# A change to a kernel

A Trainium2 kernel in Tile. Each change is traced through the code before it is run; then its result is given, and at the end why.

## The inputs

From the reference program:

~~~python
D_MODEL = 2048
BATCH = 1
SEQ = 512
DEPTH = 2
DEC_BATCH = 1
DEC_SEQ = 64
PAST_LEN = 1024
CHUNK = 64
N_EVEN = (DEPTH + 1) // 2
N_ODD = DEPTH // 2
SB_HEAD_DIM = 64
SB_HEADS = D_MODEL // 128
SB_WIDTH = SB_HEADS * SB_HEAD_DIM
SB_QBLOCK = 128
SSD_HEAD_DIM = 64
SSD_WIDTH = D_MODEL
SSD_HEADS = SSD_WIDTH // SSD_HEAD_DIM
SSD_GROUPS = 4
SSD_STATE = 128
SSD_CONV = 4
SSD_CONV_DIM = SSD_WIDTH + 2 * SSD_GROUPS * SSD_STATE
SSD_CHUNK = 64
CA_HEAD_DIM = 64
CA_WIDTH = D_MODEL
CA_HEADS = CA_WIDTH // CA_HEAD_DIM
CA_LEFT_CHUNKS = 8
CA_REL_CLIP = 128
DEEPNORM_ALPHA = (2 * DEPTH) ** 0.25
DEEPNORM_BETA = (8 * DEPTH) ** -0.25
LN_EPS = 1e-5
RMS_EPS = 1e-5
L0_SIZES = (SB_WIDTH, SB_WIDTH, SB_WIDTH, SB_WIDTH, SSD_WIDTH, SSD_CONV_DIM, SSD_HEADS)
L0_SPLITS = tuple(sum(L0_SIZES[:i + 1]) for i in range(len(L0_SIZES) - 1))
L0_IN = sum(L0_SIZES)
L0_MIX = SB_WIDTH + SSD_WIDTH
L1_IN = 4 * CA_WIDTH
kernel_name = 'hybrid_streaming_encoder_step'
~~~

The reference program's inputs, by name, type and shape:

~~~text
x_prompt: float32 [1, 512, 2048]
x_sample: float32 [1, 64, 2048]
cache_sb_k: float32 [1, 1, 1024, 16, 64]
cache_sb_v: float32 [1, 1, 1024, 16, 64]
state_ssm: float32 [1, 1, 32, 64, 128]
state_conv: float32 [1, 1, 3, 3072]
cache_band_k: float32 [1, 1, 512, 32, 64]
cache_band_v: float32 [1, 1, 512, 32, 64]
even_w_in: float32 [1, 2048, 9248]
even_conv_w: float32 [1, 4, 3072]
even_conv_b: float32 [1, 3072]
even_dt_bias: float32 [1, 32]
even_a_log: float32 [1, 32]
even_d_skip: float32 [1, 32]
even_norm_w: float32 [1, 2048]
even_w_out: float32 [1, 3072, 2048]
even_ln_g: float32 [1, 2048]
even_ln_b: float32 [1, 2048]
odd_w_in: float32 [1, 2048, 8192]
odd_rel_bias: float32 [1, 32, 257]
odd_w_out: float32 [1, 2048, 2048]
odd_ln_g: float32 [1, 2048]
odd_ln_b: float32 [1, 2048]
~~~

## The kernel

This version passes the check below. Parts that the changes do not touch are left out, as marked.

~~~python
from contextlib import ExitStack
import concourse.bass as bass
import concourse.tile as tile
from concourse import mybir
from concourse._compat import with_exitstack
F32 = mybir.dt.float32
F32R = mybir.dt.float32r
AF = mybir.ActivationFunctionType
ALU = mybir.AluOpType
PSUM = bass.MemoryType.PSUM
DRAM = bass.MemoryType.DRAM
P = 128
TP, TS = 512, 64
T = TP + TS
HALF = T // 2
CUT = 416
NK = 16
NPAIR_SB, NPAIR_CA = 8, 16
NG = 4
ALPHA = 4 ** 0.25
EPS = 1e-5
D = 2048
NEG = -1e30
NHALF = 3
C_ID, C_ONE, C_SBM = 0, 128, 256
NCONST = 576
# ... lines 27 to 30 left out
NVEC = 219
def bcast(ap, dims):
    return bass.AP(tensor=ap.tensor, offset=ap.offset, ap=[list(ap.ap[0])] + [list(x) for x in dims])
@with_exitstack
def encoder(ctx: ExitStack, tc: tile.TileContext, a):
    nc = tc.nc
    mm = nc.tensor.matmul
    act = nc.scalar.activation
    tt = nc.vector.tensor_tensor
    stt = nc.vector.scalar_tensor_tensor
    ts = nc.vector.tensor_scalar
    load = nc.sync.dma_start
    store = nc.sync.dma_start
    nc.scalar.preload_act_table_set("natural_log_exp_and_others")
    def pool(name, **kw):
        return tc.alloc_tile_pool(name=name, reuse_waits="tile", **kw)
    dram = ctx.enter_context(tc.tile_pool(name="scr", bufs=1, space=DRAM))
    cpool = pool("const", bufs=1, side="left")
    wpool = pool("w", bufs=3, side="left")
    pj = ctx.enter_context(tc.tile_pool(name="pj", bufs=2, space=PSUM))
    cst = cpool.tile([P, NCONST], F32, name="cst")
    vec = cpool.tile([P, NVEC], F32, name="vec")
# ... lines 53 to 57 left out
    o_scr0 = dram.tile([24, P, T], F32, name="o_scr0")
    o_scr1 = dram.tile([16, P, T], F32, name="o_scr1")
    y_scr = dram.tile([NK, P, T], F32, name="y_scr")
    def split(pl, src, shape, tag, bufs=None, scale=None):
        kw = {} if bufs is None else {"bufs": bufs}
        hi = pl.tile(shape, F32R, tag=tag + "h", name=tag + "h", **kw)
        lo = pl.tile(shape, F32R, tag=tag + "l", name=tag + "l", **kw)
        act(hi, src, AF.Copy)
        tt(lo, src, hi.bitcast(F32), ALU.subtract)
        return hi, lo
    def fetch(w, m, u):
        raw = wpool.tile([P, 1024], F32, tag="raw", name="raw", bufs=2)
        load(raw, w[m, u])
        return raw
    def parts(cut):
        return (slice(0, cut), slice(cut, T)), slice(512 - cut, 512 - cut + T)
    def product(w, m, nu, hi, lo, raws=(), seq=False):
        ps = pj.tile([P, 1024], F32, tag="pj", name="pj")
        ws = []
        for u in range(nu):
            ws.append(split(wpool, raws[u] if u < len(raws) else fetch(w, m, u), [P, 1024], "w"))
            if not seq:
                terms(ps, ws[u], u, hi, lo, (0, 1), u == 0, u == nu - 1)
        if seq:
            for h in range(2):
                for u in range(nu):
                    terms(ps, ws[u], u, hi, lo, (h,), u == 0, u == nu - 1)
        return ps[:, parts(HALF)[1]]
    def terms(ps, wu, u, hi, lo, halves, first, last, cut=HALF):
        wh, wl = wu
        toks, at = parts(cut)
        for k in range(8):
            c = slice(k * P, (k + 1) * P)
            for i, (st, mv) in enumerate(((wh, hi), (wh, lo), (wl, hi))):
                for h in halves:
                    v = toks[h]
                    mm(ps[:, at.start + v.start:at.start + v.stop], st[:, c], mv[u * 8 + k][:, v],
                       start=(first and k == 0 and i == 0), stop=(last and k == 7 and i == 2))
    def silu(pl, src, dst, n, tag):
        t = pl.tile([P, 580], F32, tag=tag, name=tag, bufs=2)[:, :n]
        act(t, src, AF.Abs)
        act(t, t, AF.Exp, scale=-1.0)
        act(t, t, AF.Ln, bias=one1)
        stt(t, src, 0.0, t, ALU.min, ALU.subtract)
        act(t, t, AF.Exp)
        tt(dst, src, t, ALU.mult)
    xp = pool("x0", bufs=1, side="right")
    xq = pool("xr", bufs=8, side="left")
    xh, xl, raws = [], [], []
    for k in range(NK):
        if k in (0, 6):
            raws.append(fetch(a["w_dt"], 0, k // 6))
        raw = xq.tile([P, T], F32, tag="xr", name="xr")
# ... lines 111 to 118 left out
    cs2 = s.tile([P, NCONST2], F32, name="cs2")
# ... lines 120 to 122 left out
    cs = s.tile([P, 24, 3], F32, name="cs")
    load(cs, a["cstate"])
    cvo = s.tile([P, 24, 6], F32, name="cvo")
    pd = product(a["w_dt"], 0, 2, xh, xl, raws)
    dtb = vec[:, V_DTB:V_DTB + 1]
    ea = s.tile([P, 1], F32, name="ea")
    act(ea, vec[:, V_AL:V_AL + 1], AF.Exp)
    ab = s.tile([P, T], F32, tag="c1", name="dt_a", bufs=2)
    u_ = s.tile([P, T], F32, tag="c1", name="dt_u", bufs=2)
    act(ab, pd, AF.Abs, bias=dtb)
    act(u_, pd, AF.Identity, bias=dtb)
    act(ab, ab, AF.Exp, scale=-1.0)
    act(ab, ab, AF.Ln, bias=one1)
    dt = se.tile([P, T], F32, tag="cy", name="dt", bufs=2)
    stt(dt, u_, 0.0, ab, ALU.max, ALU.add)
    cum = se.tile([P, T], F32, tag="cy", name="cum", bufs=2)
    ts(ab, dt, ea, -1.0, ALU.mult, ALU.mult)
    nc.vector.tensor_tensor_scan(cum, cs2[:, C_RST:C_RST + T], ab, initial=0.0, op0=ALU.mult, op1=ALU.add)
    cumr = s.tile([P, T], F32R, name="cumr")
    act(cumr, cum, AF.Copy)
    tt(cumr[32:64], cum[32:64], cumr.bitcast(F32)[32:64], ALU.subtract)
    selr = s.tile([P, 32], F32R, name="selr")
    act(selr, cs2[:, C_SEL:C_SEL + 32], AF.Copy)
    cumT = s.tile([P, 5, 32], F32, name="cumT")
    dtT = s.tile([P, 5, 32], F32, name="dtT")
    for src, dst in ((cum, cumT), (dt, dtT)):
        tp = pm.tile([P, 512], F32, tag="t", name="tp")
# ... lines 150 to 154 left out
    pe = pm.tile([P, 512], F32, tag="o", name="pe")
    mm(pe[:, 0:128], cs2[:, C_L127:C_L127 + P], cumT[:, 0:4, :], start=True, stop=True)
    mm(pe[:, 128:160], cs2[0:TS, C_L63:C_L63 + P], cumT[0:TS, 4, :], start=True, stop=True)
    dec = s.tile([P, 5, 32], F32, name="dec")
    act(dec, pe[:, 0:160].rearrange("p (c h) -> p c h", h=32), AF.Exp)
    te = s.tile([P, 5, 32], F32, name="te")
# ... lines 161 to 166 left out
    def conv_tile(m, tag, bufs):
        pz = product(a["w_in0"], 48 + m, 2, xh, xl)
        xc = se.tile([P, 582], F32, tag="xc", name="xc", bufs=2)
# ... lines 170 to 175 left out
        y = se.tile([P, 580], F32, tag="cy", name="cy", bufs=2)
# ... lines 177 to 180 left out
        o = s.tile([P, 580], F32, tag=tag, name=tag, bufs=bufs)
        silu(s, y[:, 0:579], o[:, 0:579], 579, "c1")
        return o
    SMP = 515
    for g in range(NG):
# ... lines 186 to 188 left out
        xdt = s.tile([P, 5, 512], F32, tag="xdt", name="xdt")
        btok = se.tile([P, 5, P], F32, tag="btok", name="btok")
        tb = pm.tile([P, 512], F32, tag="t", name="tb")
# ... lines 192 to 194 left out
        tb = pm.tile([P, 512], F32, tag="t", name="tb")
        nc.tensor.transpose(tb[0:TS, 0:P], bT[:, SMP:SMP + TS], ident)
        act(btok[0:TS, 4, :], tb[0:TS, 0:P], AF.Copy)
        pc = pm.tile([P, 512], F32, tag="o", name="pc")
# ... lines 199 to 201 left out
        cbT = s.tile([P, 4, P], F32, tag="cbT", name="cbT")
        tt(cbT, pc.rearrange("p (c t) -> p c t", t=P), bcast(tri, [[0, 4], [1, P]]), ALU.mult)
        pc = pm.tile([P, 512], F32, tag="o", name="pc")
        mm(pc[0:TS, 0:TS], bT[:, SMP:SMP + TS], cT[:, SMP:SMP + TS], start=True, stop=True)
        cbS = se.tile([TS, TS], F32, tag="cbS", name="cbS")
        tt(cbS, pc[0:TS, 0:TS], tri[0:TS, 0:TS], ALU.mult)
        hs = s.tile([P, 512], F32, tag="hs", name="hs")
        load(hs, a["ssm"][g])
        hin = [None]
        for c in range(5):
            n = P if c < 4 else TS
            t0 = c * P if c < 4 else SMP
            tx = pm.tile([P, 512], F32, tag="t", name="tx")
            for i in range(4):
                nc.tensor.transpose(tx[0:n, i * P:(i + 1) * P], xs[i][:, t0:t0 + n], ident)
            xe = se.tile([P, 512], F32, tag="xe", name="xe", bufs=2)
# ... lines 218 to 220 left out
            pst = pm.tile([P, 512], F32, tag="o", name="pst")
            mm(pst, btok[0:n, c, :], xe[0:n], start=True, stop=True)
            prev = hin[-1] if c < 4 else hs
            if prev is None:
                h = s.tile([P, 512], F32, tag="h", name="h", bufs=4)
                act(h, pst, AF.Copy)
            else:
                h = s.tile([P, 512], F32, tag="h", name="h", bufs=4) if c < 4 else \
                    se.tile([P, 512], F32, tag="xe", name="hso", bufs=2)
# ... lines 230 to 236 left out
        pcs = pm.tile([P, 1024], F32, tag="s", name="pcs")
# ... lines 238 to 242 left out
        wS = s.tile([P, 1024], F32, tag="wk", name="wS", bufs=2)
# ... lines 244 to 251 left out
        ysp = pm.tile([P, 512], F32, tag="t", name="ysp")
# ... lines 253 to 257 left out
        ys = s.tile([P, 256], F32, tag="ys", name="ys")
        act(ys, ysp[:, 0:256], AF.Copy)
        zt = []
        acc = s.tile([P, T], F32, tag="acc", name="acc")
        for i in range(4):
            pz = product(a["w_in0"], 32 + 4 * g + i, 2, xh, xl)
            z = s.tile([P, T], F32, tag="z", name="z", bufs=6)
            silu(s, pz, z, T, "c1")
            zt.append(z)
            pcb = pm.tile([P, 1024], F32, tag="s", name="pcb")
# ... lines 268 to 272 left out
            wt = s.tile([P, 1024], F32, tag="wk", name="wt", bufs=2)
            w4 = wt.rearrange("p (h c t) -> p h c t", h=2, t=P)
            ce = s.tile([P, 2, 384], F32, tag="ce", name="ce")
            tt(w4, p4, bcast(cumT[:, 0, 8 * g + 2 * i:8 * g + 2 * i + 1], [[1, 2], [32, 4], [0, P]]), ALU.subtract)
            act(ce, pcb.rearrange("p (h t) -> p h t", h=2)[:, :, P:TP], AF.Exp)
            ts(wt, wt, 0.0, None, ALU.min)
            act(wt, wt, AF.Exp)
            tt(w4, w4, bcast(cbT[:, 0, 0:1], [[0, 2], [P, 4], [1, P]]), ALU.mult)
            tt(ce, ce, bcast(cT[:, P:TP], [[0, 2], [1, 384]]), ALU.mult)
            py = pm.tile([P, 512], F32, tag="o", name="py")
            for c in range(4):
                for r in range(2):
                    q = slice(64 * r, 64 * r + 64)
                    hc = slice((2 * i + r) * 64, (2 * i + r + 1) * 64)
                    o = py[q, c * P:(c + 1) * P]
                    mm(o, xdt[:, c, hc], w4[:, r, c, :], start=True, stop=(c == 0))
                    if c:
                        mm(o, hin[c][:, hc], ce[:, r, (c - 1) * P:c * P], start=False, stop=True)
            y2 = s.tile([P, T], F32, tag="y2", name="y2", bufs=1)
            dcol = vec[:, V_D + 4 * g + i:V_D + 4 * g + i + 1]
            stt(y2[:, 0:TP], xs[i][:, 0:TP], dcol, py, ALU.mult, ALU.add)
            stt(y2[:, TP:T], xs[i][:, SMP:SMP + TS], dcol, ys[:, i * TS:(i + 1) * TS], ALU.mult, ALU.add)
            tt(z, y2, z, ALU.mult)
            if i == 0:
                act(acc, z, AF.Square)
            else:
                act(y2, z, AF.Square)
                tt(acc, acc, y2, ALU.add)
        prm = pm.tile([P, 1024], F32, tag="s", name="prm")
        for h2 in range(2):
            mm(prm[:, 224 + h2 * HALF:224 + (h2 + 1) * HALF], ones, acc[:, h2 * HALF:(h2 + 1) * HALF],
               start=True, stop=True)
        rst = s.tile([P, T], F32, tag="c1", name="rst", bufs=2)
        act(rst, prm[:, 224:224 + T], AF.Ln, scale=1.0 / 512, bias=eps1)
        act(rst, rst, AF.Exp, scale=-0.5)
        for i in range(4):
            m = 4 * g + i
            stt(zt[i], zt[i], vec[:, V_NW + m:V_NW + m + 1], rst, ALU.mult, ALU.mult)
            store(o_scr0[m], zt[i])
    store(a["o_conv"], cvo)
    s.release()
    se.release()
    pm.release()
    pm = pool("pma", bufs=1, space=PSUM)
    def qk_products(dst, c, kh, kl, qb, n):
        qh, ql = qb
        for i, (x, y) in enumerate(((qh, kh), (qh, kl), (ql, kh))):
            mm(dst, x[:, c, :], y[:, 0:n], start=(i == 0), stop=(i == 2))
    def back(ap):
        st, n = ap.ap[-1]
        return bass.AP(tensor=ap.tensor, offset=ap.offset + st * (n - 1),
                       ap=[list(x) for x in ap.ap[:-1]] + [[-st, n]])
    def heads_in(pe, pl, w, mq, mk, mv, okd, ovd, pr, qb, flipq=False, ready=None):
        pq = ready[0] if ready else product(w, mq, 2, xh, xl)
        qh, ql = qb
        for r in range(2):
            q = slice(64 * r, 64 * r + 64)
            src = pq[q].rearrange("p (c t) -> p c t", t=64)
            if flipq:
                src = back(src)
            act(qh[q, :, q], src, AF.Copy, scale=0.125)
            stt(ql[q, :, q], src, 0.125, qh.bitcast(F32)[q, :, q], ALU.mult, ALU.subtract)
        pk = ready[1] if ready else product(w, mk, 2, xh, xl)
        kf = pe.tile([P, T], F32, tag="kvf", name="kf", bufs=2)
        nc.vector.tensor_copy(kf, pk)
        store(okd[pr], kf)
        kh, kl = split(pl, kf, [P, T], "k", bufs=2)
        pv = product(w, mv, 2, xh, xl)
        vf = pe.tile([P, T], F32, tag="kvf", name="vf", bufs=2)
        nc.vector.tensor_copy(vf, pv)
        store(ovd[pr], vf)
        vt = pl.tile([P, 5, P], F32, tag="vt", name="vt", bufs=2)
        tp = pm.tile([P, 512], F32, tag="o", name="tpv")
        for b in range(4):
            nc.tensor.transpose(tp[:, b * P:(b + 1) * P], vf[:, b * P:(b + 1) * P], ident)
        act(vt[:, 0:4, :], tp.rearrange("p (c n) -> p c n", n=P), AF.Copy)
        tp = pm.tile([P, 512], F32, tag="o", name="tpv")
        nc.tensor.transpose(tp[0:TS, 0:P], vf[:, TP:T], ident)
        act(vt[0:TS, 4, :], tp[0:TS, 0:P], AF.Copy)
        return kh, kl, vt
    flip = [0]
    def evict(dst, src):
        flip[0] ^= 1
        if flip[0]:
            nc.vector.tensor_copy(dst, src)
        else:
            act(dst, src, AF.Copy)
    def transpose_chunk(wsrc, c, wts, flipq=False):
        nb = c // 2 + 1
        tp = pm.tile([P, 512], F32, tag="t", name="tpw")
        for b in range(nb):
            nc.tensor.transpose(tp[:, b * P:(b + 1) * P], wsrc[:, b * P:(b + 1) * P], ident)
        src = tp[:, 0:nb * P].rearrange("p (b h q) -> p b h q", h=2, q=64)
        evict(wts[:, 0:nb, :, 64 * c:64 * c + 64], back(src) if flipq else src)
    def transpose_new(wsrc, dst):
        tp = pm.tile([P, 512], F32, tag="t", name="tpn")
        nc.tensor.transpose(tp[0:TS, 0:P], wsrc, ident)
        evict(dst, tp[0:TS, 0:P])
    def transpose_cached(wsrc, dst):
        tp = pm.tile([P, 512], F32, tag="t", name="tpw")
        for b in range(4):
            nc.tensor.transpose(tp[:, b * P:(b + 1) * P], wsrc[:, b * P:(b + 1) * P], ident)
        evict(dst, tp.rearrange("p (b q) -> p b q", q=P))
    def prompt_pv(wts, vt):
        po = pm.tile([P, 512], F32, tag="o", name="po")
        for b in range(4):
            for r in range(2):
                q = slice(64 * r, 64 * r + 64)
                mm(po[q, b * P:TP], vt[:, b, q], wts[:, b, r, b * P:TP], start=(b == 0), stop=(b == 3))
        return po
    def sample_pv(blocks):
        po = pm.tile([P, 512], F32, tag="t", name="pos")
        for i, (w_, v_) in enumerate(blocks):
            for r in range(2):
                q = slice(64 * r, 64 * r + 64)
                mm(po[q, 0:TS], v_[:, q], w_[:, q], start=(i == 0), stop=(i == len(blocks) - 1))
        return po[:, 0:TS]
    def run_pairs(lt, npair, ndefer, heads, attend, wg, gate0, scr):
        pend = []
        for pr in range(npair):
            st = heads(pr)
            if pr < npair - ndefer:
                pg = product(wg, gate0 + pr, 2, xh, xl)
                gt = lt.tile([P, T], F32, tag="gt", name="gt", bufs=1)
                silu(lt, pg, gt, T, "st")
            else:
                gt = None
            o = attend(pr, st, gt)
            if gt is None:
                pend.append((pr, o))
            else:
                store(scr[pr], o)
        for pr, o in pend:
            pg = product(wg, gate0 + pr, 2, xh, xl)
            gt = lt.tile([P, T], F32, tag="gt", name="gt", bufs=1)
            silu(lt, pg, gt, T, "st")
            tt(o, o, gt, ALU.mult)
            store(scr[pr], o)
    def place(pl, gt, po, get_sample, flipq=False):
        o = pl.tile([P, T], F32, tag="of", name="of", bufs=5)
        if gt is None:
            nc.vector.tensor_copy(o[:, 0:TP], po)
        else:
            tt(o[:, 0:TP], po, gt[:, 0:TP], ALU.mult)
        src = get_sample()
        if flipq:
            src = back(src)
        if gt is None:
            act(o[:, TP:T], src, AF.Copy)
        else:
            tt(o[:, TP:T], src, gt[:, TP:T], ALU.mult)
        return o
    be_ = pool("sbe", bufs=1, side="left")
    be_.tile([P, 384], F32, name="pad")
    b_ = pool("sb", bufs=1, side="left")
    bl_ = pool("sbl", bufs=1, side="left")
    qbs = []
    for i in range(1):
        qb = []
        for nm in ("qh", "ql"):
            t = b_.tile([P, 9, P], F32R, name=f"{nm}{i}")
            nc.gpsimd.memset(t.bitcast(F32), 0.0)
            qb.append(t)
        qbs.append(qb)
    def sb_heads(pr):
        return heads_in(be_, b_, a["w_in0"], pr, 8 + pr, 16 + pr, a["o_sbk"], a["o_sbv"], pr, qbs[pr % len(qbs)])
    def sb_weights(z, n, scans):
        e = b_.tile([P, 512], F32, tag="e", name="e", bufs=3)
        L = b_.tile([P, 512], F32, tag="L", name="L", bufs=3)
        ev, lv = e[:, 0:n], L[:, 0:n]
        act(ev, z, AF.Abs)
        act(ev, ev, AF.Exp, scale=-1.0)
        act(ev, ev, AF.Ln, bias=one1)
        stt(ev, z, 0.0, ev, ALU.max, ALU.add)
        for lo, hi, init, total in scans:
            nc.vector.tensor_tensor_scan(rev(L, lo, hi), ones_row[:, 0:hi - lo], rev(e, lo, hi),
                                         initial=init, op0=ALU.mult, op1=ALU.add)
            if total is not None:
                nc.vector.tensor_copy(total, L[:, lo:lo + 1])
        tt(lv, z, lv, ALU.subtract)
        act(lv, lv, AF.Exp)
        return L
    def rev(t, lo, hi):
        v = t[:, lo:hi]
        return bass.AP(tensor=v.tensor, offset=v.offset + (hi - lo - 1), ap=[list(v.ap[0]), [-1, hi - lo]])
    def sb_attend(pr, st, gt):
        kh, kl, vt = st
        qb = qbs[pr % len(qbs)]
        ckh, ckl = [], []
        for h in range(2):
            ckr = be_.tile([P, 512], F32, tag="ckr", name="ckr", bufs=2)
            load(ckr, a["sbk"][pr, :, 512 * h:512 * h + 512])
            x, y = split(be_, ckr, [P, 512], "ck", bufs=2)
            ckh.append(x)
            ckl.append(y)
        cv = b_.tile([P, 8, P], F32, tag="cv", name="cv")
        load(cv, a["sbv"][pr])
        wts = b_.tile([P, 4, 2, TP], F32, tag="wts", name="wts")
        wss = b_.tile([P, 9, P], F32, tag="wss", name="wss")
        carry = b_.tile([P, 2], F32, tag="carry", name="carry", bufs=2)
        for seg in ((1, 0, 8), (3, 2), "late", "early", (7,), (6,), (5,), (4,)):
            z = pm.tile([P, 512], F32, tag="s", name="z", bufs=2)
            if isinstance(seg, str):
                h = int(seg == "late")
                for i, (x, y) in enumerate(((0, ckh), (0, ckl), (1, ckh))):
                    mm(z, qb[x][:, 8, :], y[h], start=(i == 0), stop=(i == 2))
                w = sb_weights(z, 512, [(0, 512, carry[:, 1 - h:2 - h], carry[:, 1:2] if h else None)])
                transpose_cached(w, wss[:, 4 * h:4 * h + 4, :])
                continue
            scans, at = [], 0
            for c in seg:
                n = P * (c // 2 + 1) if c < 8 else TS
                if c < 8:
                    qk_products(z[:, at:at + n], c, kh, kl, qb, n)
                else:
                    for i, (x, y) in enumerate(((0, kh), (0, kl), (1, kh))):
                        mm(z[:, at:at + n], qb[x][:, 8, :], y[:, TP:T], start=(i == 0), stop=(i == 2))
                scans.append((at, at + n, 0.0, carry[:, 0:1] if c == 8 else None))
                at += n
            if len(seg) == 3:
                tt(z[:, 0:320], z[:, 0:320], cst[:, C_SBM:C_SBM + 320], ALU.add)
            elif len(seg) == 2:
                dv = bcast(z[:, P:P + 1], [[256, 2], [1, P]])
                tt(dv, dv, cst[:, C_SBM:C_SBM + 256].rearrange("p (a b) -> p a b", b=P), ALU.add)
            else:
                dv = z[:, at - P:at]
                tt(dv, dv, cst[:, C_SBM + (1 - seg[0] % 2) * P:C_SBM + (2 - seg[0] % 2) * P], ALU.add)
            w = sb_weights(z[:, 0:at], at, scans)
            for c, (lo, hi, _, _) in zip(seg, scans):
                if c < 8:
                    transpose_chunk(w[:, lo:hi], c, wts)
                else:
                    transpose_new(w[:, lo:hi], wss[0:TS, 8, :])
        return place(bl_, gt, prompt_pv(wts, vt), lambda: sample_pv(
            [(wss[:, b, :], cv[:, b, :]) for b in range(8)] + [(wss[0:TS, 8, :], vt[0:TS, 4, :])]))
    run_pairs(bl_, NPAIR_SB, 4, sb_heads, sb_attend, a["w_in0"], 24, o_scr0[16:24])
    bl_.release()
    b_.release()
    be_.release()
    pm.release()
    xp.release()
    def mix_norm(nk, scr, w, res, gcol, bcol, cut, emit):
# ... lines 515 to 518 left out
        raws = [oa.tile([P, T], F32, name=f"or{k}") for k in range(2)]
        hi, lo = [None] * nk, [None] * nk
        def bring(pl, ks, stage):
            for k in ks:
                hi[k] = pl.tile([P, T], F32R, name=f"oh{k}")
                lo[k] = pl.tile([P, T], F32R, name=f"ol{k}")
                raw = stage[k % len(stage)]
                load(raw, scr[k])
                act(hi[k], raw, AF.Copy)
                tt(lo[k], raw, hi[k].bitcast(F32), ALU.subtract)
        bring(oa, range(3), raws)
        ob = pool("ob", bufs=1, side="left")
        bring(ob, range(3, 8), raws)
        dp = pool("d", bufs=1, side="left")
        s1, s2, cm, mu = (dp.tile([P, T], F32, name=n) for n in ("s1", "s2", "cm", "mu"))
        d = [dp.tile([P, T], F32, name=f"d{m}") for m in range(NK)]
        bring(orr, range(8, nk), d[4:])
        toks, _ = parts(cut)
        def colsum(ps, srcs):
            for i, x in enumerate(srcs):
                mm(ps, ones, x, start=(i == 0), stop=(i == len(srcs) - 1))
        def residual(m, v):
            xr = dp.tile([P, T], F32, tag="xr", name="xr", bufs=2)[:, 0:v.stop - v.start]
            load(xr, res[m][:, v])
            stt(xr, xr, ALPHA, cm[:, v], ALU.mult, ALU.subtract)
            return xr
        def deviation(m, v, xr, ps):
            tt(d[m][:, v], xr, ps, ALU.add)
            sq = dp.tile([P, T], F32, tag="sq", name="sq", bufs=2)[:, 0:v.stop - v.start]
            act(sq, d[m][:, v], AF.Square)
            return sq
        def gather(m, v, sq):
            tt(s1[:, v], (d[0] if m == 1 else s1)[:, v], d[m][:, v], ALU.add)
            tt(s2[:, v], s2[:, v], sq, ALU.add)
        def tiles(n):
            return [pj.tile([P, 1024], F32, tag="pj", name="pj") for m in range(n - 1)] + \
                [pm.tile([P, 1024], F32, tag="x", name="px")]
        at = parts(HALF)[1]
# ... lines 557 to 561 left out
        xr = dp.tile([P, T], F32, tag="xr", name="xr", bufs=2)
        load(xr, res[0])
        stt(d[0], xr, ALPHA, ps[0][:, at], ALU.mult, ALU.add)
        pc = pm.tile([P, 2, 512], F32, tag="s", name="pc")
# ... lines 566 to 576 left out
        for h in range(2):
# ... lines 578 to 590 left out
            ps = pm.tile([P, 2, 512], F32, tag="s", name="cs")
# ... lines 592 to 594 left out
            act(s1[:, v], mu[:, v], AF.Square)
            stt(s2[:, v], ps[:, 1, 0:n], 1.0 / D, s1[:, v], ALU.mult, ALU.subtract)
            act(s2[:, v], s2[:, v], AF.Ln, bias=eps1)
            act(s2[:, v], s2[:, v], AF.Exp, scale=-0.5)
        orr.release()
        emit.prepare()
        for h in range(2):
            v = toks[h]
            for m in range(NK):
                r = d[m][:, v]
                (nc.gpsimd.tensor_tensor if h else tt)(r, r, mu[:, v], ALU.subtract)
                tt(r, r, s2[:, v], ALU.mult)
                act(r, r, AF.Identity, scale=vec[:, gcol + m:gcol + m + 1], bias=vec[:, bcol + m:bcol + m + 1])
                emit.tile(m, v, r)
        pm.release()
# ... lines 610 to 612 left out
    class Mid:
        def prepare(self):
            self.xp = pool("x1", bufs=1, side="right")
            self.hi = [self.xp.tile([P, T], F32R, name=f"yh{k}") for k in range(NK)]
            self.lo = [self.xp.tile([P, T], F32R, name=f"yl{k}") for k in range(NK)]
        def tile(self, m, v, y):
            act(self.hi[m][:, v], y, AF.Copy)
            tt(self.lo[m][:, v], y, self.hi[m].bitcast(F32)[:, v], ALU.subtract)
            store(y_scr[m][:, v], y)
    class End:
        def prepare(self):
            pass
        def tile(self, m, v, y):
            store(a["o_y"][m][:, v], y)
    mid = Mid()
    mix_norm(24, o_scr0, a["w_out0"], a["xT"], V_G0, V_B0, HALF, mid)
    xh, xl = mid.hi, mid.lo
    first = [product(a["w_in1"], m, 2, xh, xl, seq=True) for m in (0, 16)]
    pm = pool("pmc", bufs=1, space=PSUM)
    ce_ = pool("cae", bufs=1, side="left")
    ce_.tile([P, 1920], F32, name="pad")
    c_ = pool("ca", bufs=1, side="left")
    cl_ = pool("cal", bufs=1, side="left")
    qbs1 = []
    for i in range(1):
        qb = []
        for nm in ("bh", "bl"):
            t = c_.tile([P, 9, P], F32R, name=f"{nm}{i}")
            nc.gpsimd.memset(t.bitcast(F32), 0.0)
            qb.append(t)
        qbs1.append(qb)
    bts = []
    for i in range(2):
        t = c_.tile([P, 640], F32, name=f"bt{i}")
        nc.gpsimd.memset(t[:, 576:640], NEG)
        bts.append(t)
    def ca_heads(pr):
        return heads_in(ce_, c_, a["w_in1"], pr, 16 + pr, 32 + pr, a["o_cak"], a["o_cav"], pr, qbs1[pr % len(qbs1)], True,
                        None if pr else first)
    def ca_attend(pr, st, gt):
        kh, kl, vt = st
        qb = qbs1[pr % len(qbs1)]
        bt = bts[pr % 2]
        rb = a["relb"]
        for r in range(2):
            q = slice(64 * r, 64 * r + 64)
            load(bt[q, 0:576], bass.AP(tensor=rb.tensor, offset=rb.offset + (2 * pr + r) * rb.shape[1],
                                       ap=[[1, 64], [1, 576]]))
        ckr = ce_.tile([P, 512], F32, tag="ckr", name="ckr")
        load(ckr, a["cak"][pr])
        store(a["o_cako"][pr], ckr[:, 64:512])
        ckh, ckl = split(ce_, ckr, [P, 512], "ck")
        cv = c_.tile([P, 4, P], F32, tag="cv", name="cv")
        load(cv, a["cav"][pr])
        store(a["o_cavo"][pr], cv)
        wts = c_.tile([P, 4, 2, TP], F32, tag="wts", name="wts")
        wss = c_.tile([P, 5, P], F32, tag="wss", name="wss")
        tsm = c_.tile([P, T], F32, tag="tsm", name="tsm")
        def normalise(t, np_, n):
            sm = c_.tile([P, 4], F32, tag="smx", name="smx", bufs=4)
            nc.vector.tensor_reduce(sm[:, 0:np_], t, axis=mybir.AxisListType.X, op=ALU.max, negate=True)
            for i in range(np_):
                act(t[:, i, :], t[:, i, :], AF.Exp, bias=sm[:, i:i + 1], accum_out=sm[:, 2 + i:3 + i])
            nc.vector.reciprocal(sm[:, 2:2 + np_], sm[:, 2:2 + np_])
            for i in range(np_):
                ts(t[:, i, :], t[:, i, :], sm[:, 2 + i:3 + i], None, ALU.mult)
        for seg in ((1, 0, 8), "cached", (3, 2), (7,), (6,), (5,), (4,)):
            z = pm.tile([P, 512], F32, tag="s", name="z", bufs=2)
            if seg == "cached":
                for i, (x, y) in enumerate(((0, ckh), (0, ckl), (1, ckh))):
                    mm(z, qb[x][:, 8, :], y, start=(i == 0), stop=(i == 2))
                tt(tsm[:, 0:512], z, bt[:, 0:512], ALU.add)
                normalise(tsm.rearrange("p (o n) -> p o n", o=1), 1, T)
                transpose_cached(tsm, wss[:, 0:4, :])
                transpose_new(tsm[:, 512:T], wss[0:TS, 4, :])
                continue
            n = P * (seg[0] // 2 + 1)
            np_ = min(len(seg), 2)
            for i in range(np_):
                qk_products(z[:, i * n:i * n + n], seg[i], kh, kl, qb, n)
            if len(seg) == 3:
                for i, (x, y) in enumerate(((0, kh), (0, kl), (1, kh))):
                    mm(z[:, 256:320], qb[x][:, 8, :], y[:, TP:T], start=(i == 0), stop=(i == 2))
                tt(tsm[:, 512:T], z[:, 256:320], bt[:, 512:576], ALU.add)
            t = c_.tile([P, 512], F32, tag="t", name="t", bufs=4)
            tv = t[:, 0:np_ * n].rearrange("p (o n) -> p o n", n=n)
            b0 = 448 + 64 * (1 - seg[0] % 2) - P * (seg[0] // 2)
            tt(tv, z[:, 0:np_ * n].rearrange("p (o n) -> p o n", n=n),
               bcast(bt[:, b0:b0 + 1], [[64, np_], [1, n]]), ALU.add)
            normalise(tv, np_, n)
            for i in range(np_):
                transpose_chunk(tv[:, i, :], seg[i], wts, True)
        return place(cl_, gt, prompt_pv(wts, vt), lambda: sample_pv(
            [(wss[:, b, :], cv[:, b, :]) for b in range(4)] + [(wss[0:TS, 4, :], vt[0:TS, 4, :])]), True)
    run_pairs(cl_, NPAIR_CA, 4, ca_heads, ca_attend, a["w_in1"], 48, o_scr1)
    cl_.release()
    c_.release()
    ce_.release()
    pm.release()
    mid.xp.release()
# ... lines 713 to 715 left out
def _consts(np):
    i = np.arange(P)
    q = i % 64
    c = np.zeros((P, NCONST), np.float32)
    c[:, C_ID:C_ID + P] = np.eye(P)
    c[:, C_ONE:C_ONE + P] = 1
    c[:, C_SBM:C_SBM + P] = np.where(i[None, :] >= 64 + q[:, None], NEG, 0)
    c[:, C_SBM + P:C_SBM + 2 * P] = np.where(i[None, :] >= q[:, None], NEG, 0)
    c[:, C_SBM + 2 * P:C_SBM + 320] = np.where(i[None, :64] >= q[:, None], NEG, 0)
    c2 = np.zeros((P, NCONST2), np.float32)
    c2[:, C_TRI:C_TRI + P] = i[None, :] >= i[:, None]
    c2[127, C_L127:C_L127 + P] = 1
    c2[63, C_L63:C_L63 + P] = 1
    c2[:, C_RST:C_RST + T] = np.arange(T)[None] % P != 0
    c2[:64, C_SEL:C_SEL + 32] = i[:64, None] % 32 == np.arange(32)[None]
    return c, c2
def _layout(x, np):
    c = np.ascontiguousarray
    def tiles(w, nk):
        m = w.shape[1] // P
        return c(w.reshape(nk // 8, 8, P, m, P).transpose(3, 0, 2, 1, 4).reshape(m, nk // 8, P, 8 * P))
    w0 = x["even_w_in"][0]
    wo = x["even_w_out"][0]
    vecs = np.zeros((P, NVEC), np.float32)
    vecs[:, V_CW:V_CW + 96] = x["even_conv_w"][0].T.reshape(24, P, 4).transpose(1, 0, 2).reshape(P, 96)
    vecs[:, V_CB:V_CB + 24] = x["even_conv_b"][0].reshape(24, P).T
    vecs[:, V_D:V_D + 16] = np.repeat(x["even_d_skip"][0], 64).reshape(16, P).T
    vecs[:, V_NW:V_NW + 16] = x["even_norm_w"][0].reshape(16, P).T
    for v, n in ((V_G0, "even_ln_g"), (V_B0, "even_ln_b"), (V_G1, "odd_ln_g"), (V_B1, "odd_ln_b")):
        vecs[:, v:v + 16] = x[n][0].reshape(16, P).T
    vecs[:, V_DTB] = np.concatenate([x["even_dt_bias"][0]] * 4)
    vecs[:, V_AL] = np.concatenate([x["even_a_log"][0]] * 4)
    vecs[:, V_EPS] = EPS
    consts, consts2 = _consts(np)
    rb = x["odd_rel_bias"][0][:, ::-1][:, :256]
    out = {
        "consts": consts,
        "consts2": consts2,
        "vecs": vecs,
        "xT": c(np.concatenate([x["x_prompt"][0].T, x["x_sample"][0].T], axis=1).reshape(NK, P, T)),
        "w_in0": tiles(w0[:, :9216], NK),
        "w_dt": tiles(np.concatenate([w0[:, 9216:]] * 4, axis=1), NK),
        "w_out0": tiles(np.concatenate([wo[1024:], wo[:1024]], axis=0), 24),
        "w_in1": tiles(x["odd_w_in"][0], NK),
        "w_out1": tiles(x["odd_w_out"][0], NK),
        "cstate": c(x["state_conv"][0, 0].T.reshape(24, P, 3).transpose(1, 0, 2)),
        "ssm": c(x["state_ssm"][0, 0].reshape(NG, 8, 64, P).transpose(0, 3, 1, 2).reshape(NG, P, 512)),
        "sbk": c(x["cache_sb_k"][0, 0].reshape(1024, 8, P).transpose(1, 2, 0)),
        "sbv": c(x["cache_sb_v"][0, 0].reshape(8, P, 8, P).transpose(2, 1, 0, 3)),
        "cak": c(x["cache_band_k"][0, 0].reshape(512, 16, P).transpose(1, 2, 0)),
# ... lines 766 to 769 left out
_OUTS = {
    "o_y": (NK, P, T), "o_sbk": (8, P, T), "o_sbv": (8, P, T), "o_ssm": (2, NG, P, 512), "o_conv": (P, 24, 6),
    "o_cak": (16, P, T), "o_cav": (16, P, T), "o_cako": (16, P, 448), "o_cavo": (16, P, 4, P),
}
def _unlayout(r, np):
    c = np.ascontiguousarray
    y = r["o_y"].reshape(D, T).T
    def heads(n, h):
        t = r[n].reshape(h * 64, T).T.reshape(T, h, 64)
        return c(t[None, None, :TP]), c(t[None, None, TP:])
# ... lines 780 to 790 left out
def kernel(**inputs):
# ... lines 792 to 797 left out
    for n, v in arrays.items():
        aps[n] = nc.dram_tensor(n, v.shape, mybir.dt.from_np(v.dtype), kind="ExternalInput").ap()
    for n, shp in _OUTS.items():
        aps[n] = nc.dram_tensor(n, shp, F32, kind="ExternalOutput").ap()
# ... lines 802 to 806 left out
~~~

## The check

Each version is built for the chip and then run in the instruction-level simulator with its race detector on. The run must end, and the outputs must be finite and agree with the reference within bounds. A version can fail by a data race, a semaphore race, a deadlock, NaN or inf, wrong values, a read of memory that it has not written, or a refusal by the build. The simulator fills memory that was never written with NaN and refuses most reads of bytes that still belong to an earlier tile. Tile gives a tile its slot at its first write; tiles of one tag take their slots in the order in which the code first writes them, while other ready work may be reordered; a deadlock over slots is found when the kernel is built. The race detector takes semaphore waits and drains, with what follows from them, as order. Queue order serves between TensorE's matmuls and transposes, except in the row-tile case below; on another engine it does not order a compute instruction's write after an earlier compute instruction's read, whatever the distance. It also counts as data races, when nothing orders them, two engines on one PSUM bank and 32-partition quadrant, reads included; two matmuls from different row tiles of one tiling mode into one bank and quadrant; and two Pool instructions in which different Q7 cores both read or both write the same 16 partitions, the cores being counted from each operand's start partition. A wait on an engine's compute instruction covers its earlier compute instructions. Most reads of SBUF or PSUM bytes last written under another tensor's name are refused, padding included.

## Change 1, to the kernel above

~~~diff
--- before.py
+++ after.py
@@ -314,29 +314,53 @@
     se.release()
     pm.release()
     pm = pool("pma", bufs=1, space=PSUM)
-    def qk_products(dst, c, kh, kl, qb, n):
-        qh, ql = qb
-        for i, (x, y) in enumerate(((qh, kh), (qh, kl), (ql, kh))):
-            mm(dst, x[:, c, :], y[:, 0:n], start=(i == 0), stop=(i == 2))
+    HD = [slice(0, 64), slice(64, 128)]
+    def qk(dst, q, kh, kl):
+        mm(dst, q, kh, start=True, stop=False)
+        mm(dst, q, kl, start=False, stop=True)
+    def qk_sample(dst, qb, kh, kl):
+        for i, (x, y) in enumerate(((0, kh), (0, kl), (1, kh))):
+            mm(dst, qb[x], y, start=(i == 0), stop=(i == 2))
+    def attention_tiles(pl):
+        keys = []
+        for i in range(2):
+            kh = [pl.tile([P, TP], F32R, name=f"kh{r}{i}") for r in range(2)]
+            kl = [pl.tile([P, TP], F32R, name=f"kl{r}{i}") for r in range(2)]
+            for r in range(2):
+                nc.gpsimd.memset(kl[r].bitcast(F32)[HD[1 - r]], 0.0)
+            keys.append((kh, kl))
+        qb = [pl.tile([P, P], F32R, name=n) for n in ("qbh", "qbl")]
+        for t in qb:
+            nc.gpsimd.memset(t.bitcast(F32), 0.0)
+        return keys, qb
     def back(ap):
         st, n = ap.ap[-1]
         return bass.AP(tensor=ap.tensor, offset=ap.offset + st * (n - 1),
                        ap=[list(x) for x in ap.ap[:-1]] + [[-st, n]])
-    def heads_in(pe, pl, w, mq, mk, mv, okd, ovd, pr, qb, flipq=False, ready=None):
+    def heads_in(pe, pl, w, mq, mk, mv, okd, ovd, pr, tiles, flipq=False, ready=None):
+        keys, qb = tiles
+        turn = back if flipq else (lambda x: x)
         pq = ready[0] if ready else product(w, mq, 2, xh, xl)
-        qh, ql = qb
-        for r in range(2):
-            q = slice(64 * r, 64 * r + 64)
-            src = pq[q].rearrange("p (c t) -> p c t", t=64)
-            if flipq:
-                src = back(src)
-            act(qh[q, :, q], src, AF.Copy, scale=0.125)
-            stt(ql[q, :, q], src, 0.125, qh.bitcast(F32)[q, :, q], ALU.mult, ALU.subtract)
+        qs = []
+        for r, q in enumerate(HD):
+            t = pl.tile([P, TP], F32R, tag=f"q{r}", name=f"q{r}")
+            src = turn(pq[q, 0:TP])
+            act(t[q], src, AF.Copy, scale=0.125)
+            stt(t[HD[1 - r]], src, 0.125, t.bitcast(F32)[q], ALU.mult, ALU.subtract)
+            qs.append(t)
+            src = turn(pq[q, TP:T])
+            act(qb[0][q, q], src, AF.Copy, scale=0.125)
+            stt(qb[1][q, q], src, 0.125, qb[0].bitcast(F32)[q, q], ALU.mult, ALU.subtract)
         pk = ready[1] if ready else product(w, mk, 2, xh, xl)
         kf = pe.tile([P, T], F32, tag="kvf", name="kf", bufs=2)
         nc.vector.tensor_copy(kf, pk)
         store(okd[pr], kf)
-        kh, kl = split(pl, kf, [P, T], "k", bufs=2)
+        kh, kl = keys[pr % 2]
+        for r, q in enumerate(HD):
+            act(kh[r][q], kf[q, 0:TP], AF.Copy)
+            act(kh[r][HD[1 - r]], kf[q, 0:TP], AF.Copy)
+            tt(kl[r][q], kf[q, 0:TP], kh[r].bitcast(F32)[q], ALU.subtract)
+        ks = split(pl, kf[:, TP:T], [P, TS], "ks")
         pv = product(w, mv, 2, xh, xl)
         vf = pe.tile([P, T], F32, tag="kvf", name="vf", bufs=2)
         nc.vector.tensor_copy(vf, pv)
@@ -349,7 +373,7 @@
         tp = pm.tile([P, 512], F32, tag="o", name="tpv")
         nc.tensor.transpose(tp[0:TS, 0:P], vf[:, TP:T], ident)
         act(vt[0:TS, 4, :], tp[0:TS, 0:P], AF.Copy)
-        return kh, kl, vt
+        return qs, kh, kl, ks, vt
     flip = [0]
     def evict(dst, src):
         flip[0] ^= 1
@@ -357,13 +381,13 @@
             nc.vector.tensor_copy(dst, src)
         else:
             act(dst, src, AF.Copy)
-    def transpose_chunk(wsrc, c, wts, flipq=False):
-        nb = c // 2 + 1
+    def transpose_tile(wsrc, r, t, wts, flipq=False):
+        nb = t + 1
         tp = pm.tile([P, 512], F32, tag="t", name="tpw")
         for b in range(nb):
             nc.tensor.transpose(tp[:, b * P:(b + 1) * P], wsrc[:, b * P:(b + 1) * P], ident)
-        src = tp[:, 0:nb * P].rearrange("p (b h q) -> p b h q", h=2, q=64)
-        evict(wts[:, 0:nb, :, 64 * c:64 * c + 64], back(src) if flipq else src)
+        src = tp[:, 0:nb * P].rearrange("p (b q) -> p b q", q=P)
+        evict(wts[:, 0:nb, r, t * P:(t + 1) * P], back(src) if flipq else src)
     def transpose_new(wsrc, dst):
         tp = pm.tile([P, 512], F32, tag="t", name="tpn")
         nc.tensor.transpose(tp[0:TS, 0:P], wsrc, ident)
@@ -426,16 +450,10 @@
     be_.tile([P, 384], F32, name="pad")
     b_ = pool("sb", bufs=1, side="left")
     bl_ = pool("sbl", bufs=1, side="left")
-    qbs = []
-    for i in range(1):
-        qb = []
-        for nm in ("qh", "ql"):
-            t = b_.tile([P, 9, P], F32R, name=f"{nm}{i}")
-            nc.gpsimd.memset(t.bitcast(F32), 0.0)
-            qb.append(t)
-        qbs.append(qb)
+    sb_tiles = attention_tiles(b_)
+    qb = sb_tiles[1]
     def sb_heads(pr):
-        return heads_in(be_, b_, a["w_in0"], pr, 8 + pr, 16 + pr, a["o_sbk"], a["o_sbv"], pr, qbs[pr % len(qbs)])
+        return heads_in(be_, b_, a["w_in0"], pr, 8 + pr, 16 + pr, a["o_sbk"], a["o_sbv"], pr, sb_tiles)
     def sb_weights(z, n, scans):
         e = b_.tile([P, 512], F32, tag="e", name="e", bufs=3)
         L = b_.tile([P, 512], F32, tag="L", name="L", bufs=3)
@@ -456,38 +474,36 @@
         v = t[:, lo:hi]
         return bass.AP(tensor=v.tensor, offset=v.offset + (hi - lo - 1), ap=[list(v.ap[0]), [-1, hi - lo]])
     def sb_attend(pr, st, gt):
-        kh, kl, vt = st
-        qb = qbs[pr % len(qbs)]
-        ckh, ckl = [], []
+        qs, kh, kl, ks, vt = st
+        cks = []
         for h in range(2):
             ckr = be_.tile([P, 512], F32, tag="ckr", name="ckr", bufs=2)
             load(ckr, a["sbk"][pr, :, 512 * h:512 * h + 512])
-            x, y = split(be_, ckr, [P, 512], "ck", bufs=2)
-            ckh.append(x)
-            ckl.append(y)
+            cks.append(split(be_, ckr, [P, 512], "ck", bufs=2))
         cv = b_.tile([P, 8, P], F32, tag="cv", name="cv")
         load(cv, a["sbv"][pr])
         wts = b_.tile([P, 4, 2, TP], F32, tag="wts", name="wts")
         wss = b_.tile([P, 9, P], F32, tag="wss", name="wss")
         carry = b_.tile([P, 2], F32, tag="carry", name="carry", bufs=2)
-        for seg in ((1, 0, 8), (3, 2), "late", "early", (7,), (6,), (5,), (4,)):
+        for seg in (((0, 0), (1, 0), "new"), ((0, 1), (1, 1)), "late", "early",
+                    ((0, 3),), ((1, 3),), ((0, 2),), ((1, 2),)):
             z = pm.tile([P, 512], F32, tag="s", name="z", bufs=2)
             if isinstance(seg, str):
                 h = int(seg == "late")
-                for i, (x, y) in enumerate(((0, ckh), (0, ckl), (1, ckh))):
-                    mm(z, qb[x][:, 8, :], y[h], start=(i == 0), stop=(i == 2))
+                qk_sample(z, qb, *cks[h])
                 w = sb_weights(z, 512, [(0, 512, carry[:, 1 - h:2 - h], carry[:, 1:2] if h else None)])
                 transpose_cached(w, wss[:, 4 * h:4 * h + 4, :])
                 continue
             scans, at = [], 0
             for c in seg:
-                n = P * (c // 2 + 1) if c < 8 else TS
-                if c < 8:
-                    qk_products(z[:, at:at + n], c, kh, kl, qb, n)
+                if c == "new":
+                    n = TS
+                    qk_sample(z[:, at:at + n], qb, *ks)
                 else:
-                    for i, (x, y) in enumerate(((0, kh), (0, kl), (1, kh))):
-                        mm(z[:, at:at + n], qb[x][:, 8, :], y[:, TP:T], start=(i == 0), stop=(i == 2))
-                scans.append((at, at + n, 0.0, carry[:, 0:1] if c == 8 else None))
+                    r, t = c
+                    n = P * (t + 1)
+                    qk(z[:, at:at + n], qs[r][:, t * P:n], kh[r][:, 0:n], kl[r][:, 0:n])
+                scans.append((at, at + n, 0.0, carry[:, 0:1] if c == "new" else None))
                 at += n
             if len(seg) == 3:
                 tt(z[:, 0:320], z[:, 0:320], cst[:, C_SBM:C_SBM + 320], ALU.add)
@@ -496,11 +512,11 @@
                 tt(dv, dv, cst[:, C_SBM:C_SBM + 256].rearrange("p (a b) -> p a b", b=P), ALU.add)
             else:
                 dv = z[:, at - P:at]
-                tt(dv, dv, cst[:, C_SBM + (1 - seg[0] % 2) * P:C_SBM + (2 - seg[0] % 2) * P], ALU.add)
+                tt(dv, dv, cst[:, C_SBM:C_SBM + P], ALU.add)
             w = sb_weights(z[:, 0:at], at, scans)
             for c, (lo, hi, _, _) in zip(seg, scans):
-                if c < 8:
-                    transpose_chunk(w[:, lo:hi], c, wts)
+                if c != "new":
+                    transpose_tile(w[:, lo:hi], c[0], c[1], wts)
                 else:
                     transpose_new(w[:, lo:hi], wss[0:TS, 8, :])
         return place(bl_, gt, prompt_pv(wts, vt), lambda: sample_pv(
@@ -633,35 +649,29 @@
     ce_.tile([P, 1920], F32, name="pad")
     c_ = pool("ca", bufs=1, side="left")
     cl_ = pool("cal", bufs=1, side="left")
-    qbs1 = []
-    for i in range(1):
-        qb = []
-        for nm in ("bh", "bl"):
-            t = c_.tile([P, 9, P], F32R, name=f"{nm}{i}")
-            nc.gpsimd.memset(t.bitcast(F32), 0.0)
-            qb.append(t)
-        qbs1.append(qb)
-    bts = []
-    for i in range(2):
-        t = c_.tile([P, 640], F32, name=f"bt{i}")
-        nc.gpsimd.memset(t[:, 576:640], NEG)
-        bts.append(t)
+    ca_tiles = attention_tiles(c_)
+    qbc = ca_tiles[1]
+    bt = c_.tile([P, T], F32, name="bt")
+    bp = [c_.tile([P, TP], F32, name=f"bp{r}") for r in range(2)]
+    for t in bp:
+        nc.gpsimd.memset(t[64:P, TP - 64:TP], NEG)
     def ca_heads(pr):
-        return heads_in(ce_, c_, a["w_in1"], pr, 16 + pr, 32 + pr, a["o_cak"], a["o_cav"], pr, qbs1[pr % len(qbs1)], True,
+        return heads_in(ce_, c_, a["w_in1"], pr, 16 + pr, 32 + pr, a["o_cak"], a["o_cav"], pr, ca_tiles, True,
                         None if pr else first)
     def ca_attend(pr, st, gt):
-        kh, kl, vt = st
-        qb = qbs1[pr % len(qbs1)]
-        bt = bts[pr % 2]
+        qs, kh, kl, ks, vt = st
         rb = a["relb"]
-        for r in range(2):
-            q = slice(64 * r, 64 * r + 64)
-            load(bt[q, 0:576], bass.AP(tensor=rb.tensor, offset=rb.offset + (2 * pr + r) * rb.shape[1],
-                                       ap=[[1, 64], [1, 576]]))
+        def bias(dst, r, u):
+            load(dst, bass.AP(tensor=rb.tensor, offset=rb.offset + (2 * pr + r) * rb.shape[1] + u,
+                              ap=[[1, 64], [1, dst.shape[1]]]))
+        for r, q in enumerate(HD):
+            bias(bt[q], r, 0)
+            bias(bp[r][0:64], r, 64)
+            bias(bp[r][64:P, 0:TP - 64], r, 128)
         ckr = ce_.tile([P, 512], F32, tag="ckr", name="ckr")
         load(ckr, a["cak"][pr])
         store(a["o_cako"][pr], ckr[:, 64:512])
-        ckh, ckl = split(ce_, ckr, [P, 512], "ck")
+        ck = split(ce_, ckr, [P, 512], "ck")
         cv = c_.tile([P, 4, P], F32, tag="cv", name="cv")
         load(cv, a["cav"][pr])
         store(a["o_cavo"][pr], cv)
@@ -676,32 +686,30 @@
             nc.vector.reciprocal(sm[:, 2:2 + np_], sm[:, 2:2 + np_])
             for i in range(np_):
                 ts(t[:, i, :], t[:, i, :], sm[:, 2 + i:3 + i], None, ALU.mult)
-        for seg in ((1, 0, 8), "cached", (3, 2), (7,), (6,), (5,), (4,)):
+        for seg in (((0, 0), (1, 0), "new"), "cached", ((0, 1), (1, 1)), ((0, 3),), ((1, 3),), ((0, 2),), ((1, 2),)):
             z = pm.tile([P, 512], F32, tag="s", name="z", bufs=2)
             if seg == "cached":
-                for i, (x, y) in enumerate(((0, ckh), (0, ckl), (1, ckh))):
-                    mm(z, qb[x][:, 8, :], y, start=(i == 0), stop=(i == 2))
+                qk_sample(z, qbc, *ck)
                 tt(tsm[:, 0:512], z, bt[:, 0:512], ALU.add)
                 normalise(tsm.rearrange("p (o n) -> p o n", o=1), 1, T)
                 transpose_cached(tsm, wss[:, 0:4, :])
                 transpose_new(tsm[:, 512:T], wss[0:TS, 4, :])
                 continue
-            n = P * (seg[0] // 2 + 1)
+            n = P * (seg[0][1] + 1)
             np_ = min(len(seg), 2)
-            for i in range(np_):
-                qk_products(z[:, i * n:i * n + n], seg[i], kh, kl, qb, n)
-            if len(seg) == 3:
-                for i, (x, y) in enumerate(((0, kh), (0, kl), (1, kh))):
-                    mm(z[:, 256:320], qb[x][:, 8, :], y[:, TP:T], start=(i == 0), stop=(i == 2))
-                tt(tsm[:, 512:T], z[:, 256:320], bt[:, 512:576], ALU.add)
             t = c_.tile([P, 512], F32, tag="t", name="t", bufs=4)
             tv = t[:, 0:np_ * n].rearrange("p (o n) -> p o n", n=n)
-            b0 = 448 + 64 * (1 - seg[0] % 2) - P * (seg[0] // 2)
-            tt(tv, z[:, 0:np_ * n].rearrange("p (o n) -> p o n", n=n),
-               bcast(bt[:, b0:b0 + 1], [[64, np_], [1, n]]), ALU.add)
+            for i in range(np_):
+                r, q0 = seg[i][0], TP - n
+                qk(z[:, i * n:i * n + n], qs[r][:, q0:q0 + P], kh[r][:, 0:n], kl[r][:, 0:n])
+            if len(seg) == 3:
+                qk_sample(z[:, 256:320], qbc, *ks)
+                tt(tsm[:, 512:T], z[:, 256:320], bt[:, 512:576], ALU.add)
+            for i in range(np_):
+                tt(tv[:, i, :], z[:, i * n:i * n + n], bp[seg[i][0]][:, TP - n:TP], ALU.add)
             normalise(tv, np_, n)
             for i in range(np_):
-                transpose_chunk(tv[:, i, :], seg[i], wts, True)
+                transpose_tile(tv[:, i, :], seg[i][0], seg[i][1], wts, True)
         return place(cl_, gt, prompt_pv(wts, vt), lambda: sample_pv(
             [(wss[:, b, :], cv[:, b, :]) for b in range(4)] + [(wss[0:TS, 4, :], vt[0:TS, 4, :])]), True)
     run_pairs(cl_, NPAIR_CA, 4, ca_heads, ca_attend, a["w_in1"], 48, o_scr1)
@@ -719,8 +727,7 @@
     c = np.zeros((P, NCONST), np.float32)
     c[:, C_ID:C_ID + P] = np.eye(P)
     c[:, C_ONE:C_ONE + P] = 1
-    c[:, C_SBM:C_SBM + P] = np.where(i[None, :] >= 64 + q[:, None], NEG, 0)
-    c[:, C_SBM + P:C_SBM + 2 * P] = np.where(i[None, :] >= q[:, None], NEG, 0)
+    c[:, C_SBM:C_SBM + 2 * P] = np.tile(np.where(i[None, :] >= i[:, None], NEG, 0), 2)
     c[:, C_SBM + 2 * P:C_SBM + 320] = np.where(i[None, :64] >= q[:, None], NEG, 0)
     c2 = np.zeros((P, NCONST2), np.float32)
     c2[:, C_TRI:C_TRI + P] = i[None, :] >= i[:, None]
~~~

### Trace

1. The diff, hunk by hunk.
 - `qk_products` goes. `HD`, `qk`, `qk_sample` and `attention_tiles` arrive, with 8 key tiles [128,512] and 2 `qb` tiles [128,128], memset on Pool.
 - `heads_in`: tags `q0`, `q1`, `ksh`, `ksl`; fixed `kh`/`kl` chosen by `pr % 2`.
 - `transpose_chunk` becomes `transpose_tile`, per head and 128 queries.
 - SB: the segments become (head, tile), with a new mask slice.
 - CA: one `bt` [128,576], two `bp` [128,512], new bias loads and segments.
 - `_consts`: the first 256 columns of `C_SBM`.

2. Contraction in `qk`. For r=0, `t[0:64]` takes the rounded q/8 and `t[64:128]` takes the remainder: `stt(t[HD[1 - r]], src, 0.125, t.bitcast(F32)[q], ...)`. `kh[0]` holds the rounded key on both halves. `kl[0]` holds the key remainder on 0:64 and zero on 64:128. The first matmul gives qh·kh + ql·kh and the second gives qh·kl + ql·0. These are the three terms of the removed code. r=1 mirrors it. Flags: start on the first, stop on the second.

3. Operands. The inputs of that `stt` are PSUM partitions q and SBUF partitions q; only the output starts at the other half. One PSUM input is within VectorE's limit. `tt(kl[r][q], kf[q,...], kh[r]...[q])` has both SBUF inputs in one quadrant. An output in another quadrant than the last output makes VectorE hold an instruction and is not a hang condition, since that needs two SBUF inputs in different quadrants. All matmul operands of `qk` and `qk_sample` are F32R, including the `ks` pair from `split`.

4. Written bytes. `q0`/`q1`: both halves are written each pair. `kh[r]`: two ACT copies cover 128 partitions. `kl[r]`: the memset covers HD[1-r], the subtract covers HD[r], and nothing later touches the zero half. `qb`: a full memset, then the diagonal blocks [q,q]; the off-diagonal blocks stay zero. `bp`: rows 0:64 are loaded over 512 columns, rows 64:128 over 448, and the last 64 columns are memset. No gap remains.

5. Does SB mask correctly? Row p of tile t is query 128t+p. Segment 0 has head 0 at 0:128, head 1 at 128:256, new at 256:320; the mask is two triangles (`j >= p`) and the unchanged sample part. Segment ((0,1),(1,1)): n=256, so the diagonals sit at 128:256 and 384:512, which `[[256, 2],[1, P]]` from column 128 hits. ((0,3),): at=512, dv is 384:512 with the first triangle. ((1,2),): dv is 256:384. Row 0 of tile 0 is all -1e30, and softplus gives 0, then exp gives 0: finite.

6. Carry in SB: "new" writes `carry[:, 0:1]` from scan (256,320). "late" (h=1) starts with `carry[:, 0:1]` and totals into `carry[:, 1:2]`; "early" starts with that. This chain is as before.

7. CA indices. The old index was p + 512 - 64c + j for query 64c+63-p, so it equals 575 - (query - key). Now `back` reverses all 512 queries, and tile t sits at column TP-n = 384-128t, with partition p holding query 128t+127-p. The required index is 448-128t+p+j. For p<64, `bp` column 384-128t+j loaded with offset 64 gives that. For p≥64, the row is p-64 and the offset 128, which gives the same. Trips: t=0, p=0, j=0 gives 448; t=1, p=64, j=0 gives 384; t=3, p=127, j=447 gives 638. The largest access, 63+64+511 or 63+128+447, is 638, the old 63+575.

8. CA mask. Rows p≥64 are queries of chunk 2t. Columns 448:512 of `bp` map to j ≥ 128t+64, the keys of chunk 2t+1, and get NEG. Rows p<64 may see every loaded key. This matches the removed 576:640 NEG block. The sample still uses `bt[:, 0:512]` and `bt[:, 512:576]`, with `qbc` reversed and `place(..., True)` turning it back.

9. `transpose_tile`: tile t writes `wts[:, 0:t+1, r, 128t:128t+128]`; `back` reverses the 128 queries for CA, restoring natural order. `prompt_pv` reads `wts[:, b, r, b*P:TP]`, tiles t≥b, and each wrote block b. For b=3, only tile 3 is read and it is written.

10. Space, bytes per partition, with `vec` padded to 896. Common: const 3200, w 32768, x tiles 73728. SB: `be_` 1536+4608+4096+8192 = 18432; `b_` keys 16384, qb 1024, q 4096, ks 512, vt 5120, e and L 12288, cv 4096, wts 16384, wss 4608, carry 64 = 64576; `bl_` 2304+4640+11520 = 18464. Total 211168. CA: `ce_` 18432; `c_` 22016 + bt 2304 + bp 4096 + vt 5120 + cv 2048 + wts 16384 + wss 2560 + tsm 2304 + smx 128 + t 8192 = 65152; `cl_` 18464. Total 211744. Usable is about 208 KiB = 212992, so about 1248 remain on the printed lines. Lines 53 to 57 are left out.

11. Slots and order. `q0`, `q1`, `ksh`, `ksl` have one slot. Pair 1's write of `q0` waits for the last `qk` of pair 0, ((0,2),) for head 0. Those matmuls need `z`, `tpw` and weights, none of which waits on pair 1's `pj` tiles, so no cycle forms. The old single `qb` set had the same wait through WAR. Fixed `kh`/`kl` of set 0 are rewritten at pair 2, after pair 0's reads, by tracked WAR; `bt` and `bp` likewise wait for pair 0's adds before their DMA.

12. PSUM banks. ACT reads `pq[q, TP:T]` (columns 736:800, bank 1) while VectorE's `stt` reads `pq[q, 0:TP]` (224:736, banks 0 and 1) on the same quadrants. Tile serialises two engines on one bank of a tensor. In `z`, groups close before the next start, and finished data survives a clear of the bits.

13. Pool neighbours. The memsets run `kl00[64:128]`, `kl10[0:64]`, `kl01[64:128]`, `kl11[0:64]`, then `qbh` and `qbl` whole. Counted from the start partition, cores 0-3 serve 64:128 in the first and cores 4-7 in `qbh`. Could this be the Pool data race? The bytes are in distinct live tiles: no element is written by two of these memsets, and a race is defined as two accesses to the same memory. If the detector judges by partitions alone, it would object here, and no wait between the memsets is visible. The Trainium skill, on the GPSIMD engine, states the danger as stale bytes when one core reads what another wrote, which does not occur here. This remains the open risk.

14. Weighing. Algebra, masks, bias indices, coverage and slots close on printed lines, and space fits narrowly. The riskiest new access is the half-partition Pool memset beside the full `qb` memsets, closed by the disjoint tiles of `attention_tiles`; the next is the `bp` indexing, closed by `bias(bp[r][64:P, 0:TP - 64], r, 128)`. The forecast is a pass, with a Pool data race as the alternative.

Verdict before the run: it passes the check (chance of passing: 69 in 100).

### Result

The version passed the check.

## Why change 1 passed

A near version was refused by the build:

~~~text
ValueError: Not enough space for pool "cal" with 18.0625 kb per partition, max_allocated=0 in MemoryType.SB. There was 12.34375 kb per partition left
  Pool allocated at kernel.py:46
  line 803, in kernel: encoder(tc, aps)
~~~

From that version to this one (the hunks that bear on the fault; 8 others are left out):

~~~diff
--- before.py
+++ after.py
@@ -316,33 +316,50 @@
     pm = pool("pma", bufs=1, space=PSUM)
     HD = [slice(0, 64), slice(64, 128)]
-    def qk(dst, r, q, kh, kl):
+    def qk(dst, q, kh, kl):
         mm(dst, q, kh, start=True, stop=False)
-        mm(dst, q[HD[r]], kl[HD[r]], start=False, stop=True)
-    def key_parts(pl, n, tag, bufs):
-        kh = [pl.tile([P, n], F32R, tag=f"{tag}h{r}", name=f"{tag}h{r}", bufs=bufs) for r in range(2)]
-        kl = pl.tile([P, n], F32R, tag=tag + "l", name=tag + "l", bufs=bufs)
-        return kh, kl
+        mm(dst, q, kl, start=False, stop=True)
+    def qk_sample(dst, qb, kh, kl):
+        for i, (x, y) in enumerate(((0, kh), (0, kl), (1, kh))):
+            mm(dst, qb[x], y, start=(i == 0), stop=(i == 2))
+    def attention_tiles(pl):
+        keys = []
+        for i in range(2):
+            kh = [pl.tile([P, TP], F32R, name=f"kh{r}{i}") for r in range(2)]
+            kl = [pl.tile([P, TP], F32R, name=f"kl{r}{i}") for r in range(2)]
+            for r in range(2):
+                nc.gpsimd.memset(kl[r].bitcast(F32)[HD[1 - r]], 0.0)
+            keys.append((kh, kl))
+        qb = [pl.tile([P, P], F32R, name=n) for n in ("qbh", "qbl")]
+        for t in qb:
+            nc.gpsimd.memset(t.bitcast(F32), 0.0)
+        return keys, qb
     def back(ap):
         st, n = ap.ap[-1]
         return bass.AP(tensor=ap.tensor, offset=ap.offset + st * (n - 1),
                        ap=[list(x) for x in ap.ap[:-1]] + [[-st, n]])
-    def heads_in(pe, pl, w, mq, mk, mv, okd, ovd, pr, flipq=False, ready=None):
+    def heads_in(pe, pl, w, mq, mk, mv, okd, ovd, pr, tiles, flipq=False, ready=None):
+        keys, qb = tiles
+        turn = back if flipq else (lambda x: x)
         pq = ready[0] if ready else product(w, mq, 2, xh, xl)
         qs = []
         for r, q in enumerate(HD):
-            t = pl.tile([P, T], F32R, tag=f"q{r}", name=f"q{r}")
-            src = back(pq[q]) if flipq else pq[q]
+            t = pl.tile([P, TP], F32R, tag=f"q{r}", name=f"q{r}")
+            src = turn(pq[q, 0:TP])
             act(t[q], src, AF.Copy, scale=0.125)
             stt(t[HD[1 - r]], src, 0.125, t.bitcast(F32)[q], ALU.mult, ALU.subtract)
             qs.append(t)
+            src = turn(pq[q, TP:T])
+            act(qb[0][q, q], src, AF.Copy, scale=0.125)
+            stt(qb[1][q, q], src, 0.125, qb[0].bitcast(F32)[q, q], ALU.mult, ALU.subtract)
         pk = ready[1] if ready else product(w, mk, 2, xh, xl)
         kf = pe.tile([P, T], F32, tag="kvf", name="kf", bufs=2)
         nc.vector.tensor_copy(kf, pk)
         store(okd[pr], kf)
-        kh, kl = key_parts(pl, T, "k", 2)
+        kh, kl = keys[pr % 2]
         for r, q in enumerate(HD):
-            act(kh[r][q], kf[q], AF.Copy)
-            act(kh[r][HD[1 - r]], kf[q], AF.Copy)
-            tt(kl[q], kf[q], kh[r].bitcast(F32)[q], ALU.subtract)
+            act(kh[r][q], kf[q, 0:TP], AF.Copy)
+            act(kh[r][HD[1 - r]], kf[q, 0:TP], AF.Copy)
+            tt(kl[r][q], kf[q, 0:TP], kh[r].bitcast(F32)[q], ALU.subtract)
+        ks = split(pl, kf[:, TP:T], [P, TS], "ks")
         pv = product(w, mv, 2, xh, xl)
         vf = pe.tile([P, T], F32, tag="kvf", name="vf", bufs=2)
@@ -641,16 +650,15 @@
     c_ = pool("ca", bufs=1, side="left")
     cl_ = pool("cal", bufs=1, side="left")
-    bts, bps = [], []
-    for i in range(2):
-        bts.append(c_.tile([P, T], F32, name=f"bt{i}"))
-        bps.append([c_.tile([P, TP], F32, name=f"bp{i}{r}") for r in range(2)])
-        for t in bps[-1]:
-            nc.gpsimd.memset(t[64:P, TP - 64:TP], NEG)
+    ca_tiles = attention_tiles(c_)
+    qbc = ca_tiles[1]
+    bt = c_.tile([P, T], F32, name="bt")
+    bp = [c_.tile([P, TP], F32, name=f"bp{r}") for r in range(2)]
+    for t in bp:
+        nc.gpsimd.memset(t[64:P, TP - 64:TP], NEG)
     def ca_heads(pr):
-        return heads_in(ce_, c_, a["w_in1"], pr, 16 + pr, 32 + pr, a["o_cak"], a["o_cav"], pr, True,
+        return heads_in(ce_, c_, a["w_in1"], pr, 16 + pr, 32 + pr, a["o_cak"], a["o_cav"], pr, ca_tiles, True,
                         None if pr else first)
     def ca_attend(pr, st, gt):
-        qs, kh, kl, vt = st
-        bt, bp = bts[pr % 2], bps[pr % 2]
+        qs, kh, kl, ks, vt = st
         rb = a["relb"]
         def bias(dst, r, u):
~~~

The place that the message reports is SBUF while pool `cal` is placed. The near version lacked 18.0625 - 12.34375 = 5.71875 KiB, or 5856 bytes per partition.

From it to this version, a single `bt` and one pair `bp` replace the two sets in `bts, bps`, saving 6400 bytes. The cached keys, now `split(ce_, ckr, [P, 512], "ck")` with one `ckr`, save a further 4096; their hunk is among those left out, so that figure cannot be recounted here. The fixed key tiles, `qb`, 512-column `q0`/`q1` and `ks` take 22016 bytes against 18432, adding 3584. The net saving is 6912, so 6912 - 5856 = 1056 bytes remain.

The deciding rule comes from the message: a pool must fit in what is left. `bt = c_.tile([P, T], F32, name="bt")` and the one `bp` pair are the lines that matter most; a second set would need 6400 bytes and be refused again (not run).

The values hold because `nc.gpsimd.memset(kl[r].bitcast(F32)[HD[1 - r]], 0.0)` keeps the remainder's other half zero, so two full-height matmuls give the three wanted terms. The near version's sliced second matmul never ran, so its run says nothing of that line.

On a chip. No chip run of this version is shown, and a pass in the simulator leaves that open.

The trace in hindsight. The forecast was right. Step 10 decided it, finding that CA fits narrowly. It is false in "`bl_` 18464" and "`cl_` 18464": the two 2320-byte `st` slots pad to 2336, giving 18496, which is the message's 18.0625 KiB. Its totals 211168 and 211744 become 211200 and 211776, and "about 1248 remain" becomes about 1216 on printed lines. The message, with the 4096 bytes of the left-out hunk, implies 1056. Step 13 is unsupported where it says that a race is defined as two accesses to the same memory: the check as stated counts Pool cores by partitions, and step 14 rests on the same reason. No Pool race was reported for these memsets; as the check counts Pool cores by partitions, not the disjoint bytes but some ordering between them is likely why. It also bears out the mask, bias and slot reasoning of steps 5 to 8 and 11.

To carry over. When fixed or double-buffered tiles replace others in a nearly full SBUF, sum each open pool in bytes with every slot padded to 32, and allow for tiles in unprinted lines before calling a margin of about 1 KiB safe.
